# A change to a kernel

A Trainium2 kernel in Tile. Each change is traced through the code before it is run; then its result is given, and at the end why.

## The inputs

From the reference program:

~~~python
D_MODEL = 1024
BATCH = 1
SEQ = 2048
DEPTH = 1
GLA_HEADS = 4
GLA_DK = 64
GLA_DV = 128
GLA_QK_WIDTH = GLA_HEADS * GLA_DK
GLA_WIDTH = GLA_HEADS * GLA_DV
GATE_RANK = 16
GATE_NORMALIZER = 16.0
CHUNK = 64
CONV_WIDTH = D_MODEL // 2
CONV_GROUPS = 8
CONV_K = 3
MIX_WIDTH = GLA_WIDTH + CONV_WIDTH
D_FF = int(math.ceil(8 * D_MODEL / 3 / 256) * 256)
NORM_EPS = 1e-6
COL_Q = GLA_QK_WIDTH
COL_K = GLA_QK_WIDTH
COL_V = GLA_WIDTH
COL_G = GLA_WIDTH
COL_A = GATE_RANK
COL_CB = CONV_WIDTH
COL_CC = CONV_WIDTH
COL_CH = CONV_WIDTH
IN_COLS = COL_Q + COL_K + COL_V + COL_G + COL_A + COL_CB + COL_CC + COL_CH
kernel_name = "hymba_gla_shortconv_block"
_drawn_inputs = setup_inputs
def setup_inputs(seed: int = 0) -> dict:
    key = jax.random.key(seed)
    ks = jax.random.split(key, 16)
    f32 = jnp.float32
    n = lambda k, shape, scale: (jax.random.normal(k, shape, f32) * scale)
    return {
        "x": n(ks[0], (BATCH, SEQ, D_MODEL), 1.0),
        "norm1_g": 1.0 + n(ks[1], (DEPTH, D_MODEL), 0.02),
        "w_in": n(ks[2], (DEPTH, D_MODEL, IN_COLS), D_MODEL ** -0.5),
        "w_gate_up": n(ks[3], (DEPTH, GATE_RANK, GLA_QK_WIDTH), GATE_RANK ** -0.5),
        "b_gate": n(ks[4], (DEPTH, GLA_QK_WIDTH), 0.01),
        "gla_norm_g": 1.0 + n(ks[5], (DEPTH, GLA_DV), 0.02),
        "conv_w": n(ks[6], (DEPTH, CONV_K, CONV_WIDTH), CONV_K ** -0.5),
        "w_out": n(ks[7], (DEPTH, MIX_WIDTH, D_MODEL), MIX_WIDTH ** -0.5),
        "norm2_g": 1.0 + n(ks[8], (DEPTH, D_MODEL), 0.02),
        "w_ffn_gate": n(ks[9], (DEPTH, D_MODEL, D_FF), D_MODEL ** -0.5),
        "w_ffn_up": n(ks[10], (DEPTH, D_MODEL, D_FF), D_MODEL ** -0.5),
        "w_ffn_down": n(ks[11], (DEPTH, D_FF, D_MODEL), D_FF ** -0.5),
        "norm_f_g": 1.0 + n(ks[12], (D_MODEL,), 0.02),
    }
def setup_inputs(seed=0):
    import zlib
    import numpy as np
    out = dict(_drawn_inputs(seed))
    spreads = {}
    factors = {'b_gate': 8.0, 'gla_norm_g': 6.834, 'norm2_g': 4.98, 'norm_f_g': 2.887}
    for name, (base, spread) in spreads.items():
        noise = np.random.default_rng([zlib.crc32(name.encode()), seed]).standard_normal(out[name].shape)
        drawn = base * np.exp(spread * noise) if base else spread * noise
        out[name] = __import__('jax').numpy.asarray(drawn.astype(out[name].dtype))
    for name, factor in factors.items():
        out[name] = (out[name] * factor).astype(out[name].dtype)
    return out
~~~

## The kernel

This version passes the check below.

~~~python
from contextlib import ExitStack
from collections import deque
from itertools import chain
import concourse.bass as bass
import concourse.tile as tile
from concourse import mybir
from concourse._compat import with_exitstack
from concourse.masks import make_identity
F32 = mybir.dt.float32
F32R = mybir.dt.float32r
U32 = mybir.dt.uint32
AF = mybir.ActivationFunctionType
ALU = mybir.AluOpType
PSUM = bass.MemoryType.PSUM
DRAM = bass.MemoryType.DRAM
P = 128
D = 1024
SEQ = 2048
PB = 512
NB = SEQ // PB
KD = D // P
PT = PB // P
HEADS = 4
DFF = 2816
NF = DFF // P
GROUPS = (0, 2, 5, 8)
LAST_GROUP = GROUPS[-1]
EPS = 1e-6
PRODUCTS = [
    ("A11", "B11"), ("S2", "T2"), ("S1", "T1"), ("S3", "T3"),
    ("A12", "B21"), ("A22", "T4"), ("S4", "B22"),
]
LATER = ("T3", "B21", "T4", "B22")
C_G1, C_G2, C_GF, C_BG, C_GN, C_CW = 0, 8, 16, 24, 26, 27
N_SMALL = 39
@with_exitstack
def tile_hymba_block(ctx, tc, x, xt, win, wa, wgu, wout, wffn, wdown, wdown_first, small, out):
    nc = tc.nc
    act, dve, pool, pe = nc.scalar, nc.vector, nc.gpsimd, nc.tensor
    def pool_of(name, bufs, **kw):
        return ctx.enter_context(tc.tile_pool(name=name, bufs=bufs, **kw))
    const = pool_of("const", 1)
    opp = pool_of("opp", 28)
    rawp = pool_of("rawp", 2)
    wqp = pool_of("wqp", 4)
    tp = pool_of("tp", 9)
    tiny = pool_of("tiny", 2)
    ps = pool_of("ps", 8, space=PSUM)
    dram = pool_of("dram", 1, space=DRAM)
    mixing = ExitStack()
    mixer = mixing.enter_context(tc.tile_pool(name="mixer", bufs=1))
    mtiny = mixing.enter_context(tc.tile_pool(name="mtiny", bufs=2))
    bx = [mixing.enter_context(tc.tile_pool(name="bx", bufs=11)), None]
    ident = mixer.tile([P, P], F32, name="ident")
    make_identity(nc, ident)
    ones = const.tile([P, P], F32, name="ones")
    dve.memset(ones[:], 1.0)
    mask = mixer.tile([P, 2, P], F32, name="mask")
    dve.memset(mask[:], 1.0)
    pool.affine_select(
        out=mask[:], in_=mask[:], compare_op=ALU.is_ge, fill=0.0, base=0,
        pattern=[[0, 2], [1, P]], channel_multiplier=-1,
    )
    one_t = ones[:, 0:1]
    sml = const.tile([P, N_SMALL], F32, name="sml")
    nc.sync.dma_start(sml[:], small)
    wgu_sb = mixer.tile([P, 256], F32, name="wgu_sb")
    wa_sb = mixer.tile([P, (KD + 1) * 64], F32R, name="wa_sb")
    dve.memset(wa_sb[:, KD * 64 :].bitcast(F32), 0.0)
    scores = mixer.tile([P, HEADS, P], F32, name="scores")
    dve.memset(scores[:], 0.0)
    carry = mixer.tile([P, HEADS, P], F32, name="carry")
    dve.memset(carry[:], 0.0)
    state = [mixer.tile([P, P], F32, name=f"state{i}") for i in range(2)]
    halo = mixer.tile([P, 4, 2], F32, name="halo")
    dve.memset(halo[:], 0.0)
    def scratch(name, n):
        return [
            [dram.tile([P, PB], F32, name=f"{name}{b}_{i}") for i in range(n)] for b in range(NB)
        ]
    s_kq, s_d, s_v, s_g = scratch("sk", 4), scratch("sd", 2), scratch("sv", 4), scratch("sg", 4)
    s_x1 = scratch("sx", KD)
    s_mix = [[dram.tile([P, 2, PB], F32, name=f"sm{b}_{k}") for k in range(4)] for b in range(NB)]
    s_gla = [dram.tile([P, HEADS, 2, PB], F32, name=f"sgla{b}") for b in range(NB)]
    s_act = [
        [
            {
                n: dram.tile([P, 2, PB], F32, name=f"sa{half}_{m}_{n}")
                for n in ("B11", "B12", "B21", "B22", "T1", "T2", "T3", "T4")
            }
            for m in range(NF // 2)
        ]
        for half in range(2)
    ]
    s_h2 = {n: [dram.tile([P, PB], F32, name=f"sf{n}_{k}") for k in range(4)] for n in LATER}
    s_h2p = {
        n: [dram.tile([P, 2, PB], F32, name=f"sh{n}_{k}") for k in range(4)] for _, n in PRODUCTS
    }
    s_h1 = {
        n: [dram.tile([P, 2, PB], F32, name=f"si{n}_{k}") for k in range(4)] for _, n in PRODUCTS
    }
    s_rb = [dram.tile([P, PB], F32, name=f"srb{b}") for b in range(NB)]
    def col(c):
        return sml[:, c : c + 1]
    def bank(name="mm"):
        return ps.tile([P, PB], F32, name=name, tag="mm")
    def tt(name):
        return tp.tile([P, PB], F32, name=name, tag="t")
    def bt(name, shape=(P, PB)):
        return bx[0].tile(list(shape), F32, name=name, tag="b")
    def load(dst, src):
        return nc.sync.dma_start(dst, src)
    def store(dst, src):
        return nc.sync.dma_start(dst, src)
    last_hi, raw_loads = [], []
    def split(src, hi, lo):
        last_hi[:] = [act.activation(hi, src, AF.Copy)]
        return dve.tensor_tensor(lo, src, hi.bitcast(F32), ALU.subtract)
    def rsqrt(y, v, l, y0):
        act.activation(l, v, AF.Ln)
        act.activation(y0, l, AF.Exp, scale=-0.5)
        dve.tensor_tensor(l, y0, y0, ALU.mult)
        dve.scalar_tensor_tensor(l, l, -0.5, v, ALU.mult, ALU.mult)
        dve.scalar_tensor_tensor(y, l, 1.5, y0, ALU.add, ALU.mult)
    def column_rstd(ssq, n, rb=None):
        rb = ssq if rb is None else rb
        tot = bank("tot")
        pe.matmul(tot[:], ones[:], ssq[:], start=True, stop=True)
        finish_rstd(rb, tot, n)
        return rb
    def finish_rstd(v, tot, n):
        l, y0 = bt("l"), bt("y0")
        dve.tensor_scalar(v[:], tot[:], 1.0 / n, EPS, ALU.mult, ALU.add)
        rsqrt(v[:], v[:], l[:], y0[:])
    background = []
    pace, ahead, hurry = [0], [], []
    def step():
        while background:
            try:
                next(background[0])
                return
            except StopIteration:
                background.pop(0)
    def tick():
        pace[0] += 1
        if pace[0] % 2 == 0 or hurry:
            step()
        elif ahead and pace[0] % 4 == 1:
            next(ahead[0], None)
    def unhurried():
        hurry.clear()
        yield
    def drain_background(until=lambda: False):
        while background and not until():
            step()
    def split_op(src):
        o = opp.tile([P, 2, PB], F32R, name="op", tag="op")
        split(src, o[:, 0, :], o[:, 1, :])
        return o
    def no_operands():
        return {b: [] for _, b in PRODUCTS}
    def combine(src, g, rb, put):
        order = [kj for k in range(4) for kj in ((k, 0), (k, 1), (k + 4, 1), (k + 4, 0))]
        ahead = deque()
        def fetch():
            if order:
                k, j = order.pop(0)
                h = bt("h")
                load(h[:], src(k, j))
                ahead.append((k, j, h))
        def quad():
            k, j, h = ahead.popleft()
            fetch()
            return scaled(col(g + k), rb[j], h)
        fetch()
        fetch()
        for k in range(4):
            b11 = quad()
            put("B11", k, b11)
            yield
            b12, t1 = quad(), bt("t1")
            pool.tensor_tensor(t1[:], b12[:], b11[:], ALU.subtract)
            put("T1", k, t1)
            yield
            b22 = quad()
            pool.tensor_tensor(t1[:], b22[:], t1[:], ALU.subtract)
            put("T2", k, t1)
            yield
            pool.tensor_tensor(b12[:], b22[:], b12[:], ALU.subtract)
            put("T3", k, b12)
            yield
            b21 = quad()
            put("B21", k, b21)
            yield
            pool.tensor_tensor(t1[:], t1[:], b21[:], ALU.subtract)
            put("T4", k, t1)
            yield
            put("B22", k, b22)
            yield
    def build_first(quad, w, later):
        ops = {b: [] for _, b in PRODUCTS}
        h, o = {}, {}
        quarters = ("A11", "A12"), ("A21", "A22")
        los = []
        for j in range(2):
            for r in range(2):
                o[r, j] = bank()
            for k in range(KD):
                with ExitStack() as stack:
                    if len(los) > 1:
                        stack.enter_context(tc.issue_after(los[-2].ins))
                    h[k, j] = quad(k, j)
                x = opp.tile([P, 2, PB], F32R, name="op", tag="op")
                los.append(split(h[k, j][:], x[:, 0, :], x[:, 1, :]))
                if (j, k) == (0, 3):
                    rbs[1] = column_rstd(later, D)
                name = ("B11", "B12")[j] if k < 4 else ("B21", "B22")[j]
                ops.setdefault(name, []).append(x)
                c = slice(k % 4 * P, (k % 4 + 1) * P)
                for r in range(2):
                    q = w[quarters[r][k // 4]]
                    pe.matmul(o[r, j][:], q[:, 0, c], x[:, 0, :], start=k == 0, stop=False)
                    pe.matmul(o[r, j][:], q[:, 0, c], x[:, 1, :], start=False, stop=False)
                    pe.matmul(o[r, j][:], q[:, 1, c], x[:, 0, :], start=False, stop=k == KD - 1)
        for k in range(4):
            t1 = bt("t1")
            b11, b12, b21, b22 = h[k, 0], h[k, 1], h[k + 4, 0], h[k + 4, 1]
            for n, y, a, b in (
                ("T1", t1, b12, b11), ("T2", t1, b22, t1), ("T3", b12, b22, b12), ("T4", t1, t1, b21)
            ):
                pool.tensor_tensor(y[:], a[:], b[:], ALU.subtract)
                ops[n].append(split_op(y[:]))
        return ops, [(r, j, o[r, j], True) for j in range(2) for r in range(2)]
    def weight_quarter(src):
        n = src.shape[-1]
        h = wqp.tile([P, 2, PB], F32R, name="wq", tag="wq")[:, :, 0:n]
        split(src, h[:, 0, :], h[:, 1, :])
        return h
    def raw_weights(src):
        n = src.shape[-1]
        raw = rawp.tile([P, 4 * PB], F32, name="raw", tag="raw")[:, 0 : 4 * n]
        raw = raw.rearrange("p (a n) -> p a n", a=4)
        raw_loads.append(load(raw, src))
        return raw
    def unit_weights(src):
        raw = raw_weights(src)
        n = src.shape[-1]
        a11, a12, a22, a21 = [raw[:, i, :] for i in range(4)]
        s1 = rawp.tile([P, PB], F32, name="s1", tag="s1", bufs=1)[:, 0:n]
        w = {"A11": weight_quarter(a11)}
        pool.tensor_tensor(s1, a21, a22, ALU.add)
        pool.tensor_tensor(a21, a11, a21, ALU.subtract)
        pool.tensor_tensor(a11, s1, a11, ALU.subtract)
        w["S2"] = weight_quarter(a11)
        w["S1"] = weight_quarter(s1)
        w["S3"] = weight_quarter(a21)
        w["A12"] = weight_quarter(a12)
        w["A22"] = weight_quarter(a22)
        pool.tensor_tensor(a12, a12, a11, ALU.subtract)
        w["S4"] = weight_quarter(a12)
        return w
    def product_step(o, w, op, k, first):
        n = len(op)
        c = slice(k * P, (k + 1) * P)
        wh, wl = w[:, 0, c], w[:, 1, c]
        xh, xl = op[k][:, 0, :], op[k][:, 1, :]
        pe.matmul(o[:], wh, xh, start=first and k == 0, stop=False, skip_group_check=True)
        pe.matmul(o[:], wh, xl, start=False, stop=False, skip_group_check=True)
        return pe.matmul(o[:], wl, xh, start=False, stop=k == n - 1, skip_group_check=True)
    def unit(src, ops):
        w = unit_weights(src)
        o = [None] * 7
        def mul(i, bank_of=None):
            o[i] = bank() if bank_of is None else o[bank_of]
            n, m = PRODUCTS[i]
            for k in range(len(ops[m])):
                product_step(o[i], w[n], ops[m], k, bank_of is None)
            tick()
        mul(0)
        p1 = tt("p1")
        act.activation(p1[:], o[0][:], AF.Copy)
        mul(1)
        u2 = tt("u2")
        dve.tensor_tensor(u2[:], o[1][:], p1[:], ALU.add)
        mul(2)
        mul(3, 1)
        dve.tensor_tensor(p1[:], o[1][:], p1[:], ALU.add)
        c22 = tt("c22")
        dve.tensor_tensor(c22[:], o[2][:], p1[:], ALU.add)
        mul(4, 0)
        mul(5)
        dve.tensor_tensor(p1[:], p1[:], o[5][:], ALU.subtract)
        mul(6, 2)
        dve.tensor_tensor(u2[:], u2[:], o[2][:], ALU.add)
        return [(0, 0, o[0], True), (1, 1, c22, False), (1, 0, p1, False), (0, 1, u2, False)]
    def settled(c, in_psum):
        if not in_psum:
            return c
        s = tt("c11")
        act.activation(s[:], c[:], AF.Copy)
        return s
    last_silu = []
    def silu(c, in_psum):
        s = tt("sg") if in_psum else c
        last_silu[:] = [act.activation(s[:], c[:], AF.Silu)]
        return s
    rbs = {}
    def row_stats(b):
        ssq = mtiny.tile([P, PT, 2], F32, name="ssq", tag="ssq")
        for t in range(PT):
            for e in range(2):
                xn = bt("xn")
                r0 = b * PB + t * P
                load(xn[:], x[r0 : r0 + P, e * PB : (e + 1) * PB])
                act.activation(xn[:], xn[:], AF.Square, accum_out=ssq[:, t, e : e + 1])
            yield
        v, l, y0 = [mtiny.tile([P, PT], F32, name=n, tag=n) for n in ("msq", "rl", "ry")]
        dve.tensor_tensor(v[:], ssq[:, :, 0], ssq[:, :, 1], ALU.add)
        dve.tensor_scalar(v[:], v[:], 1.0 / D, EPS, ALU.mult, ALU.add)
        rsqrt(v[:], v[:], l[:], y0[:])
        rb_ps = bank("rb_ps")
        for t in range(PT):
            rep = mtiny.tile([P, P], F32, name="rep", tag="rep")
            dve.tensor_copy(rep[:], v[:, t : t + 1].to_broadcast([P, P]))
            pe.transpose(rb_ps[:, t * P : (t + 1) * P], rep[:], ident[:])
        rb = bt("rb2")
        act.activation(rb[:], rb_ps[:], AF.Copy)
        store(s_rb[b][:], rb[:])
    raws, first_weights, last_load = {}, {}, []
    def first_stats():
        for j in range(2):
            for k in range(KD):
                h = bt("h") if j else tt("h")
                raws[j, k] = h
                last_load[:] = [load(h[:], xt[j, :, k, :])]
            if j == 0:
                raw = raw_weights(win[0])
        ssq = [tiny.tile([P, PB], F32, name="rb2", tag="rb") for _ in range(2)]
        for j in range(2):
            for k in range(KD):
                if k == 0:
                    act.activation(ssq[j][:], raws[j, k][:], AF.Square)
                else:
                    q = opp.tile([P, 2, PB], F32, name="q", tag="op")
                    act.activation(q[:, 0, :], raws[j, k][:], AF.Square)
                    add = pool if j else dve
                    add.tensor_tensor(ssq[j][:], ssq[j][:], q[:, 0, :], ALU.add)
            if j == 0:
                rbs[0] = column_rstd(ssq[0], D)
                for n, i in (("A11", 0), ("A21", 3), ("A12", 1), ("A22", 2)):
                    first_weights[n] = weight_quarter(raw[:, i, :])
        return ssq[1]
    def scaled(g, rb, h):
        dve.scalar_tensor_tensor(h[:], h[:], g, rb[:], ALU.mult, ALU.mult)
        return h
    def gate_weights():
        raw = bt("wa", (P, KD, 32))
        load(raw[:], wa)
        w = wa_sb[:, 0 : KD * 64].rearrange("p (k e c) -> p k e c", e=2, c=32)
        split(raw[:], w[:, :, 0, :], w[:, :, 1, :])
        yield
    def build_h(later):
        def quad(k, j):
            return scaled(col(C_G1 + k), rbs[j], raws[j, k])
        return build_first(quad, first_weights, later)
    def h1_ahead():
        rb = []
        for j in range(2):
            r = tiny.tile([P, PB], F32, name="rb2", tag="rb")
            load(r[:], s_rb[2 + j][:])
            rb.append(r)
        def put(n, k, h):
            hi, lo = [bx[0].tile([P, PB], F32R, name=e, tag="b") for e in ("hi", "lo")]
            split(h[:], hi[:], lo[:])
            for e, y in enumerate((hi, lo)):
                store(s_h1[n][k][:, e, :], y[:].bitcast(F32))
        yield from combine(lambda k, j: xt[2 + j, :, k, :], C_G1, rb, put)
    def load_pairs(src):
        ops = no_operands()
        for _, n in PRODUCTS:
            ops[n] = [load_pair(p) for p in src[n]]
        return ops
    def load_pair(src):
        o = opp.tile([P, 2, PB], F32R, name="op", tag="op")
        load(o[:].bitcast(F32), src[:])
        return o
    def gate(half, ops):
        for j, names in enumerate((("B11", "B21"), ("B11", "T1", "B22"))):
            a = bank("a_ps")
            for i, n in enumerate(names):
                k0 = 4 if n in ("B21", "B22") else 0
                for k in range(4):
                    w = wa_sb[:, (k0 + k) * 64 : (k0 + k) * 64 + P]
                    for e in range(2):
                        pe.matmul(
                            a[:], w, ops[n][k][:, e, :], start=(i, k, e) == (0, 0, 0),
                            stop=i == len(names) - 1 and k == 3 and e == 1,
                            skip_group_check=True,
                        )
            a_sb = bt("a_sb")
            act.activation(a_sb[:], a[:], AF.Copy)
            yield
            yield from forget_gate(2 * half + j, a_sb)
    def forget_gate(b, a_sb):
        em, dn, el = [
            mtiny.tile([P, 2, PT], F32, name=n, tag=n, bufs=4) for n in ("em", "dn", "el")
        ]
        for i in range(2):
            z = bank("z")
            pe.matmul(
                z[:], wgu_sb[0:64, i * P : (i + 1) * P], a_sb[0:64, :], start=True, stop=True
            )
            bg = col(C_BG + i)
            t1, t2 = bt("g1"), bt("g2")
            act.activation(t1[:], z[:], AF.Abs, bias=bg)
            dve.tensor_scalar(t2[:], z[:], bg, 0.0, ALU.add, ALU.min)
            act.activation(t1[:], t1[:], AF.Exp, scale=-1.0)
            act.activation(t1[:], t1[:], AF.Ln, bias=one_t)
            dve.tensor_tensor(t2[:], t2[:], t1[:], ALU.subtract)
            for t in range(PT):
                s = slice(t * P, (t + 1) * P)
                dve.tensor_tensor_scan(t1[:, s], ones[:], t2[:, s], 0.0, ALU.mult, ALU.add)
            bs = t1.rearrange("p (a b) -> p a b", b=P)
            dd = t2.rearrange("p (a b) -> p a b", b=P)
            act.activation(em[:, i, :], bs[:, :, 63], AF.Exp, scale=1.0 / 16.0)
            dve.tensor_tensor(dd, bs, bs[:, :, 63:64].to_broadcast([P, PT, P]), ALU.subtract)
            act.activation(el[:, i, :], dd[:, :, P - 1], AF.Exp, scale=1.0 / 16.0)
            dve.tensor_tensor(dn[:, i, :], em[:, i, :], el[:, i, :], ALU.mult)
            store(s_d[b][i][:], t2[:])
            yield
        decays[b] = em, dn, el
    def in_proj(half, ops, first):
        def units():
            for u in range(12):
                with ExitStack() as stack:
                    if half == 0 and u == 1:
                        stack.enter_context(tc.issue_after(last_load[0].ins))
                    yield first if u == 0 and first else unit(win[u], ops)
        units = units()
        for dst, i0 in ((s_kq, 0), (s_kq, 2), (s_v, 0), (s_v, 2)):
            for r, j, c, p in next(units):
                store(dst[2 * half + j][i0 + r][:], settled(c, p)[:])
        for i0 in (0, 2):
            for r, j, c, p in next(units):
                store(s_g[2 * half + j][i0 + r][:], silu(c, p)[:])
        background.append(gla_half(half))
        for i0 in (0, 2):
            cc = {(r, j): settled(c, p) for r, j, c, p in next(units)}
            ch = {(r, j): c for r, j, c, _ in next(units)}
            for r in range(2):
                i = i0 + r
                for j in range(2):
                    s = tp.tile([P, PB + 2], F32, name="u", tag="t")
                    dve.tensor_tensor(s[:, 2:], ch[r, j][:], cc[r, j][:], ALU.mult)
                    dve.tensor_copy(s[:, 0:2], halo[:, i, :])
                    dve.tensor_copy(halo[:, i, :], s[:, PB : PB + 2])
                    y = cc[r, j]
                    dve.tensor_scalar(y[:], s[:, 0:PB], col(C_CW + i), None, ALU.mult)
                    for n in (1, 2):
                        dve.scalar_tensor_tensor(
                            y[:], s[:, n : n + PB], col(C_CW + 4 * n + i), y[:], ALU.mult, ALU.add
                        )
            for r, j, c, _ in next(units):
                y = cc[r, j]
                dve.tensor_tensor(y[:], c[:], y[:], ALU.mult)
                hi = tp.tile([P, PB], F32R, name="hi", tag="t")
                split(y[:], hi[:], y[:].bitcast(F32R))
                dst = s_mix[2 * half + j][i0 + r]
                store(dst[:, 0, :], hi[:].bitcast(F32))
                store(dst[:, 1, :], y[:])
    def gla_half(half):
        chunks = [(b, t) for b in (2 * half, 2 * half + 1) for t in range(PT)]
        with tc.issue_after(last_silu[0].ins):
            tables = act.preload_act_table_set("natural_log_exp_and_others")
        with tc.issue_after(tables.ins):
            nxt = gla_load(*chunks[0])
        for n, (b, t) in enumerate(chunks):
            cur = nxt
            s = gla_scores(b, t, *cur)
            yield
            if n + 1 < len(chunks):
                nxt = gla_load(*chunks[n + 1])
            o = gla_outputs(b, t, *s)
            yield
            gla_finish(b, t, *o)
            done.add((b, t))
            yield
    decays = {}
    done = set()
    def gla_load(b, t):
        s = slice(t * P, (t + 1) * P)
        kq, e, vt, g = [bt(n, (P, 4, P)) for n in ("kq", "ee", "vt", "gt")]
        for dst, src in ((kq, s_kq[b]), (e[:, 2:4, :], s_d[b]), (vt, s_v[b]), (g, s_g[b])):
            for i, r in enumerate(src):
                load(dst[:, i, :], r[:, s])
        act.activation(e[:, 0:2, :], e[:, 2:4, :], AF.Exp, scale=-1.0 / 16.0)
        act.activation(e[:, 2:4, :], e[:, 2:4, :], AF.Exp, scale=1.0 / 16.0)
        dve.tensor_tensor(kq[:, 0:2, :], kq[:, 0:2, :], e[:, 0:2, :], ALU.mult)
        dve.scalar_tensor_tensor(
            kq[:, 2:4, :], kq[:, 2:4, :], 0.125, e[:, 2:4, :], ALU.mult, ALU.mult
        )
        return kq, e, vt, g
    def gla_scores(b, t, kq, kt, v, g):
        sc = [ps.tile([P, 2, P], F32, name="sc", tag="mm") for _ in range(2)]
        for i in range(2):
            for e in range(2):
                r = slice(64 * e, 64 * e + 64)
                pe.matmul(sc[e][:, i, :], kq[r, i, :], kq[r, 2 + i, :], start=True, stop=True)
        smv = scores.rearrange("p (i e) c -> p e i c", e=2)
        for e in range(2):
            dve.copy_predicated(smv[:, e], mask[:].bitcast(U32), sc[e][:])
        kt_ps = ps.tile([P, 2, P], F32, name="kt_ps", tag="mm")
        for i in range(2):
            pe.transpose(kt_ps[:, i, :], kq[:, i, :], ident[:])
        v_ps = ps.tile([P, HEADS, P], F32, name="v_ps", tag="mm")
        for h in range(HEADS):
            pe.transpose(v_ps[:, h, :], v[:, h, :], ident[:])
        act.activation(kt[:, 0:2, :], kt_ps[:], AF.Copy)
        act.activation(v[:], v_ps[:], AF.Copy)
        if b or t:
            em = decays[b][0]
            for h in range(HEADS):
                i, r = h // 2, slice(64 * (h % 2), 64 * (h % 2) + 64)
                act.activation(carry[r, h, :], state[i][r, :], AF.Copy, scale=em[r, i, t : t + 1])
        return kq, kt, v, g
    def gla_outputs(b, t, kq, kt, v, g):
        first = b == 0 and t == 0
        _, dn, el = decays[b]
        o = ps.tile([P, HEADS, P], F32, name="o_ps", tag="mm")
        for h in range(HEADS):
            pe.matmul(o[:, h, :], scores[:, h, :], v[:, h, :], start=True, stop=first)
            if not first:
                pe.matmul(o[:, h, :], kq[:, 2 + h // 2, :], carry[:, h, :], start=False, stop=True)
        if b < NB - 1 or t < PT - 1:
            kv = ps.tile([P, 2, P], F32, name="kv", tag="mm")
            for i in range(2):
                for e in range(2):
                    pe.matmul(
                        kv[64 * e : 64 * e + 64, i, :], kt[:, i, 64 * e : 64 * e + 64],
                        v[:, 2 * i + e, :], start=True, stop=True,
                    )
            for i in range(2):
                last = el[:, i, t : t + 1]
                if first:
                    dve.tensor_scalar(state[i][:], kv[:, i, :], last, None, ALU.mult)
                else:
                    kvs = mtiny.tile([P, P], F32, name="kvs", tag="kvs")
                    dve.tensor_scalar(kvs[:], kv[:, i, :], last, None, ALU.mult)
                    dve.scalar_tensor_tensor(
                        state[i][:], state[i][:], dn[:, i, t : t + 1], kvs[:], ALU.mult, ALU.add
                    )
        ssq, l, y0 = [mtiny.tile([P, HEADS], F32, name=n, tag=n) for n in ("hsq", "hl", "hy")]
        sq = mtiny.tile([P, P], F32, name="sq", tag="rep")
        for h in range(HEADS):
            act.activation(sq[:], o[:, h, :], AF.Square, accum_out=ssq[:, h : h + 1])
        dve.tensor_scalar(ssq[:], ssq[:], 1.0 / P, EPS, ALU.mult, ALU.add)
        rsqrt(ssq[:], ssq[:], l[:], y0[:])
        osb = bt("osb", (P, HEADS, P))
        rs = ssq[:].rearrange("p (h c) -> p h c", c=1).to_broadcast([P, HEADS, P])
        dve.tensor_tensor(osb[:], o[:], rs, ALU.mult)
        return osb, g
    def gla_finish(b, t, osb, g):
        ot = ps.tile([P, HEADS, P], F32, name="ot", tag="mm")
        for h in range(HEADS):
            pe.transpose(ot[:, h, :], osb[:, h, :], ident[:])
        dve.scalar_tensor_tensor(osb[:], ot[:], col(C_GN), g[:], ALU.mult, ALU.mult)
        split(osb[:], g[:].bitcast(F32R), osb[:].bitcast(F32R))
        for e, y in enumerate((g, osb)):
            store(s_gla[b][:, :, e, t * P : (t + 1) * P], y[:])
    def plain_weights(src, n):
        raw = rawp.tile([P, 4, PB], F32, name="raw", tag="raw")
        load(raw[:, 0:n, :], src)
        for i in range(n):
            h = weight_quarter(raw[:, i, :])
            for k in range(4):
                yield h[:, 0, k * P : (k + 1) * P], h[:, 1, k * P : (k + 1) * P]
    def sum_squares(ssq, y, first):
        if first:
            act.activation(ssq[:], y, AF.Square)
        else:
            q = tt("q")
            act.activation(q[:], y, AF.Square)
            pool.tensor_tensor(ssq[:], ssq[:], q[:], ALU.add)
    def build_mix(half):
        def pair(b, k):
            return load_pair(s_gla[b][:, k] if k < HEADS else s_mix[b][k - HEADS])
        return [[pair(2 * half + j, k) for j in range(2)] for k in range(KD)]
    def out_proj(half, ops, ahead=None, rest=None):
        ssq = []
        ws = chain.from_iterable(plain_weights(wout[u], 4) for u in range(4))
        for d0 in range(0, KD, 2):
            o = {(e, j): bank() for e in range(2) for j in range(2)}
            for k in range(KD):
                for e in range(2):
                    wh, wl = next(ws)
                    for j in range(2):
                        m = ops[k][j]
                        pe.matmul(o[e, j][:], wh, m[:, 0, :], start=k == 0, stop=False)
                        pe.matmul(o[e, j][:], wh, m[:, 1, :], start=False, stop=False)
                    for j in range(2):
                        pe.matmul(
                            o[e, j][:], wl, ops[k][j][:, 0, :], start=False, stop=k == KD - 1
                        )
                if k == 3:
                    ys = {}
                    for e in range(2):
                        for j in range(2):
                            ys[e, j] = tt("y")
                            load(ys[e, j][:], xt[2 * half + j, :, d0 + e, :])
                if half:
                    for _ in range(1 if d0 == KD - 2 else 2):
                        next(rest if d0 == KD - 2 else ahead, None)
                tick()
            if d0 == 0:
                ssq += [
                    tiny.tile([P, PB], F32, name=f"ssx{j}", tag=f"ssx{j}", bufs=1)
                    for j in range(2)
                ]
            for e in range(2):
                for j in range(2):
                    b, dt = 2 * half + j, d0 + e
                    y = ys[e, j]
                    dve.tensor_tensor(y[:], y[:], o[e, j][:], ALU.add)
                    store(s_x1[b][dt][:], y[:])
                    sum_squares(ssq[j], y[:], dt == 0)
        return ssq
    def h2_first(ssq, ops):
        for _ in range(6):
            yield
        rb = []
        for j in range(2):
            rb.append(tiny.tile([P, PB], F32, name="rb2", tag="rb"))
            column_rstd(ssq[j], D, rb[j])
            yield
        def put(n, k, h):
            if n in LATER:
                store(s_h2[n][k][:], h[:])
            else:
                ops[n].append(split_op(h[:]))
        yield from combine(lambda k, j: s_x1[j][k][:], C_G2, rb, put)
    def h2_rest(ops):
        hs = deque()
        order = [(n, k) for n in LATER for k in range(4)]
        def fetch():
            if order:
                n, k = order.pop(0)
                h = bt("h")
                load(h[:], s_h2[n][k][:])
                hs.append((n, h))
        for _ in range(4):
            fetch()
        while hs:
            for _ in range(2):
                n, h = hs.popleft()
                ops[n].append(split_op(h[:]))
                fetch()
            yield
    def h2_ahead(ssq):
        rb = []
        for j in range(2):
            for _ in range(2):
                yield
            rb.append(column_rstd(ssq[j], D))
        def put(n, k, h):
            store_split(s_h2p[n][k], h)
        yield from combine(lambda k, j: s_x1[2 + j][k][:], C_G2, rb, put)
    def load_h2():
        ops, loads = no_operands(), raw_loads[-2]
        for _, n in PRODUCTS:
            for k in range(4):
                o = opp.tile([P, 2, PB], F32R, name="op", tag="op")
                with tc.issue_after(loads.ins):
                    load(o[:].bitcast(F32), s_h2p[n][k][:])
                ops[n].append(o)
        return ops
    def ffn_up(half, ops):
        for m in range(NF // 2):
            us = unit(wffn[2 * m], ops)
            sg = {(r, j): silu(c, p) for r, j, c, p in us}
            for r, j, c, _ in unit(wffn[2 * m + 1], ops):
                s = sg[r, j]
                dve.tensor_tensor(s[:], c[:], s[:], ALU.mult)
            b11, b12, b21, b22 = [sg[r, j] for r in range(2) for j in range(2)]
            t1, t2, t3, t4 = [bt(n) for n in ("t1", "t2", "t3", "t4")]
            for y, p, q in ((t1, b12, b11), (t2, b22, t1), (t3, b22, b12), (t4, t2, b21)):
                pool.tensor_tensor(y[:], p[:], q[:], ALU.subtract)
            values = [("B11", b11), ("B21", b21), ("B22", b22)]
            if half == 1 and m >= LAST_GROUP:
                values.append(("B12", b12))
            values += [("T1", t1), ("T2", t2), ("T3", t3), ("T4", t4)]
            background.insert(0, split_later(s_act[half][m], values))
    def split_later(dst, values):
        for n, y in values:
            store_split(dst[n], y)
            yield
    def store_split(dst, y):
        o = bx[1].tile([P, 2, PB], F32R, name="so", tag="so")
        split(y[:], o[:, 0, :], o[:, 1, :])
        store(dst[:], o[:].bitcast(F32))
    def act_op(half, m, n):
        o = opp.tile([P, 2, PB], F32R, name="op", tag="op")
        load(o[:].bitcast(F32), s_act[half][m][n][:])
        return o
    def ffn_down(half):
        y = {}
        for u, m0 in enumerate(GROUPS):
            ms = range(m0, m0 + (3 if u else 2))
            last = m0 == LAST_GROUP
            if last:
                drain_background()
            ops = {n: [act_op(half, m, n) for m in ms] for _, n in PRODUCTS}
            if u == 0:
                for d in range(KD):
                    pair = opp.tile([P, 2, PB], F32, name="y", tag="op") if d < KD - 1 else None
                    for j in range(2):
                        y[d, j] = bt("y")[:] if pair is None else pair[:, j, :]
                        with tc.issue_after(raw_loads[-1].ins):
                            load(y[d, j], s_x1[2 * half + j][d][:])
            if last and half:
                ssq = [
                    tiny.tile([P, PB], F32, name=f"ssx{j}", tag=f"ssx{j}", bufs=1) for j in range(2)
                ]
            for d0 in range(0, KD, 2):
                src = wdown[4 * u - 4 + d0 // 2] if u else wdown_first[d0 // 2]
                if last and half and d0 == KD - 2:
                    last_unit(src, ops, [act_op(half, m, "B12") for m in ms], y, ssq)
                    break
                for r, j, c, p in unit(src, ops):
                    yy = y[d0 + r, j]
                    eng = dve if p or last and half and r != j else pool
                    eng.tensor_tensor(yy, c[:], yy, ALU.add)
                    if last and half:
                        sum_squares(ssq[j], yy, d0 == 0 and r == j)
                    elif last:
                        store(s_x1[2 * half + j][d0 + r][:], yy)
        if half == 0:
            background.append(finish_later(half))
    def finish_later(half):
        for j in range(2):
            ssq = tiny.tile([P, PB], F32, name="ssx0", tag="ssx0", bufs=1)
            for d in range(KD):
                y = bt("y")
                load(y[:], s_x1[2 * half + j][d][:])
                yield
                sum_squares(ssq, y[:], d == 0)
            yield
            rb = column_rstd(ssq, D)
            for d in range(KD):
                y = bt("y")
                load(y[:], s_x1[2 * half + j][d][:])
                yield
                dve.scalar_tensor_tensor(y[:], y[:], col(C_GF + d), rb[:], ALU.mult, ALU.mult)
                store(out[2 * half + j, :, d, :], y[:])
    def last_unit(src, ops, b12, y, ssq):
        raw = raw_weights(src)
        w = [weight_quarter(raw[:, i, :]) for i in (0, 1, 3, 2)]
        columns = (ops["B11"], ops["B21"]), (b12, ops["B22"])
        with tc.issue_after(last_hi[0].ins):
            act.preload_act_table_set("natural_log_exp_and_others")
        def norm(j, qs):
            tot = bank("tot")
            for i, q in enumerate(qs):
                pe.matmul(tot[:], ones[:], q[:], start=i == 0, stop=i == len(qs) - 1)
            finish_rstd(qs[0], tot, D)
        def scale(j, rb):
            for d in range(KD):
                yy = y[d, j]
                if d % 3 == 1:
                    act.activation(yy, yy, AF.Copy, scale=col(C_GF + d))
                    pool.tensor_tensor(yy, yy, rb[:], ALU.mult)
                else:
                    dve.scalar_tensor_tensor(
                        yy, yy, col(C_GF + d), rb[:], ALU.mult, ALU.mult
                    )
                load(out[2 + j, :, d, :], yy)
        qs = [ssq[:1], ssq[1:]]
        for j in range(2):
            for r in range(2):
                o = bank()
                with ExitStack() as stack:
                    if j or r:
                        stack.enter_context(tc.issue_after(done.ins))
                    for i in range(2):
                        for k in range(len(b12)):
                            done = product_step(o, w[2 * r + i], columns[j][i], k, i == 0)
                yy = y[KD - 2 + r, j]
                dve.tensor_tensor(yy, o[:], yy, ALU.add)
                q = tt("q")
                act.activation(q[:], yy, AF.Square)
                qs[j].append(q)
                if j and not r:
                    norm(0, qs[0])
        norm(1, qs[1])
        for j in range(2):
            scale(j, qs[j][0])
    act.preload_act_table_set("natural_log_exp_and_others")
    later = first_stats()
    load(wgu_sb[:], wgu)
    ops, first = build_h(later)
    hurry.append(True)
    background.extend(
        [gate_weights(), gate(0, ops), row_stats(2), row_stats(3), unhurried(), h1_ahead()]
    )
    in_proj(0, ops, first)
    drain_background(lambda: len(background) < 2)
    ops = load_pairs(s_h1)
    background.append(gate(1, ops))
    in_proj(1, ops, None)
    drain_background(lambda: (1, PT - 1) in done)
    ssq = out_proj(0, build_mix(0))
    drain_background(lambda: (3, PT - 1) in done)
    h2 = no_operands()
    ssq = out_proj(1, build_mix(1), h2_first(ssq, h2), h2_rest(h2))
    ahead.append(h2_ahead(ssq))
    mixing.close()
    bx[:] = [
        ctx.enter_context(tc.tile_pool(name=n, bufs=bufs, reuse_waits="tile"))
        for n, bufs in (("fx", 11), ("fo", 3))
    ]
    for half in range(2):
        ffn_up(half, load_h2() if half else h2)
        ffn_down(half)
    drain_background()
_INS = ["x", "xt", "win", "wa", "wgu", "wout", "wffn", "wdown", "wdown_first", "small"]
_OUTS = [((NB, P, KD, PB), "float32")]
def _layout(i):
    import numpy as np
    c = np.ascontiguousarray
    x = np.asarray(i["x"])[0]
    w = np.asarray(i["w_in"])[0]
    q, k, v, g, a = 0, 256, 512, 1024, 1536
    cb, cc, ch = 1552, 2064, 2576
    def tiles(m, c0):
        return m[:, c0 : c0 + P].reshape(-1, P, P)
    def unit(m, c0, c1):
        t0, t1 = tiles(m, c0), tiles(m, c1)
        quads = [t0[:4], t0[4:], t1[4:], t1[:4]]
        return np.stack(quads).transpose(2, 0, 1, 3).reshape(P, 4, PB)
    win = [unit(w, s, s + P) for s in (k, q, v, v + 256, g, g + 256)]
    for i0 in (0, 256):
        win += [unit(w, s + i0, s + i0 + P) for s in (cc, ch, cb)]
    wa = np.zeros((P, KD, 32), w.dtype)
    wa[:, :, :16] = w[:, a : a + 16].reshape(KD, P, 16).transpose(1, 0, 2)
    wgu = np.zeros((4, 32, 256), w.dtype)
    wgu[:, :16] = np.asarray(i["w_gate_up"])[0]
    wg, wu = np.asarray(i["w_ffn_gate"])[0], np.asarray(i["w_ffn_up"])[0]
    ff = []
    for m in range(NF // 2):
        ff += [unit(s, 2 * m * P, (2 * m + 1) * P) for s in (wg, wu)]
    def stream(m, n, group):
        t = np.stack([tiles(m, d * P) for d in range(KD)])
        t = t.reshape(KD // group, group, -1, P, P).transpose(0, 2, 1, 3, 4).reshape(n, 16, P, P)
        return t.transpose(0, 2, 1, 3).reshape(n, P, 4, PB)
    wd = np.asarray(i["w_ffn_down"])[0]
    def down(m0, n):
        us = []
        for d0 in range(0, KD, 2):
            t0, t1 = [tiles(wd, (d0 + e) * P)[2 * m0 : 2 * (m0 + n)] for e in range(2)]
            us.append(np.stack([t0[0::2], t0[1::2], t1[1::2], t1[0::2]]))
        return np.stack(us).transpose(0, 3, 1, 2, 4).reshape(-1, P, 4, n * P)
    small = np.concatenate(
        [
            np.asarray(i["norm1_g"])[0].reshape(8, P),
            np.asarray(i["norm2_g"])[0].reshape(8, P),
            np.asarray(i["norm_f_g"]).reshape(8, P),
            np.asarray(i["b_gate"])[0].reshape(2, P),
            np.asarray(i["gla_norm_g"])[0].reshape(1, P),
            np.asarray(i["conv_w"])[0].reshape(12, P),
        ]
    ).T
    return {
        "x": c(x),
        "xt": c(x.reshape(NB, PB, KD, P).transpose(0, 3, 2, 1)),
        "win": c(np.stack(win)),
        "wa": wa,
        "wgu": wgu.reshape(P, 256),
        "wout": c(stream(np.asarray(i["w_out"])[0], 4, 2)),
        "wffn": c(np.stack(ff)),
        "wdown": c(np.concatenate([down(m0, 3) for m0 in (2, 5, 8)])),
        "wdown_first": c(down(0, 2)),
        "small": c(small),
    }
def kernel(**inputs):
    import numpy as _np
    import concourse.bacc as _bacc
    import concourse.tile as _tile
    from concourse import mybir as _mybir
    from concourse.bass_utils import run_bass_kernel_spmd as _run
    nc = _bacc.Bacc("TRN2", target_bir_lowering=False, num_devices=1)
    given = _layout(inputs)
    arrays, args = {}, []
    for name in _INS:
        a = given[name]
        arrays[f"in_{name}_dram"] = a
        args.append(
            nc.dram_tensor(
                f"in_{name}_dram", a.shape, _mybir.dt.from_np(a.dtype), kind="ExternalInput"
            ).ap()
        )
    for i, (shape, dtype) in enumerate(_OUTS):
        dt = _mybir.dt.from_np(_np.dtype(dtype))
        args.append(nc.dram_tensor(f"out_{i}_dram", shape, dt, kind="ExternalOutput").ap())
    with _tile.TileContext(nc, schedule_with_timeline_sim=True) as tc:
        tile_hymba_block(tc, *args)
    r = _run(nc, [arrays], core_ids=[0])
    o = r.results[0]["out_0_dram"]
    return o.transpose(0, 3, 2, 1).reshape(1, SEQ, D)
~~~

## The check

Each version is built for the chip and then run in the instruction-level simulator with its race detector on. The run must end, and the outputs must be finite and agree with the reference within bounds. A version can fail by a data race, a semaphore race, a deadlock, NaN or inf, wrong values, a read of memory that it has not written, or a refusal by the build. The simulator fills memory that was never written with NaN and refuses most reads of bytes that still belong to an earlier tile. Tile gives a tile its slot at its first write; tiles of one tag take their slots in the order in which the code first writes them, while other ready work may be reordered; a deadlock over slots is found when the kernel is built.

## Change 1, to the kernel above

~~~diff
--- before.py
+++ after.py
@@ -27,10 +27,10 @@
 LAST_GROUP = GROUPS[-1]
 EPS = 1e-6
 PRODUCTS = [
-    ("A11", "B11"), ("S2", "T2"), ("S1", "T1"), ("S3", "T3"),
-    ("A12", "B21"), ("A22", "T4"), ("S4", "B22"),
+    ("A11", "B11"), ("S1", "T1"), ("S2", "T2"), ("S4", "B22"),
+    ("S3", "T3"), ("A12", "B21"), ("A22", "T4"),
 ]
-LATER = ("T3", "B21", "T4", "B22")
+LATER = ("B22", "T3", "B21", "T4")
 C_G1, C_G2, C_GF, C_BG, C_GN, C_CW = 0, 8, 16, 24, 26, 27
 N_SMALL = 39
 @with_exitstack
@@ -192,7 +192,7 @@
             b21 = quad()
             put("B21", k, b21)
             yield
-            pool.tensor_tensor(t1[:], t1[:], b21[:], ALU.subtract)
+            pool.tensor_tensor(t1[:], b21[:], t1[:], ALU.subtract)
             put("T4", k, t1)
             yield
             put("B22", k, b22)
@@ -226,7 +226,7 @@
             t1 = bt("t1")
             b11, b12, b21, b22 = h[k, 0], h[k, 1], h[k + 4, 0], h[k + 4, 1]
             for n, y, a, b in (
-                ("T1", t1, b12, b11), ("T2", t1, b22, t1), ("T3", b12, b22, b12), ("T4", t1, t1, b21)
+                ("T1", t1, b12, b11), ("T2", t1, b22, t1), ("T3", b12, b22, b12), ("T4", t1, b21, t1)
             ):
                 pool.tensor_tensor(y[:], a[:], b[:], ALU.subtract)
                 ops[n].append(split_op(y[:]))
@@ -251,13 +251,13 @@
         pool.tensor_tensor(s1, a21, a22, ALU.add)
         pool.tensor_tensor(a21, a11, a21, ALU.subtract)
         pool.tensor_tensor(a11, s1, a11, ALU.subtract)
+        w["S1"] = weight_quarter(s1)
         w["S2"] = weight_quarter(a11)
-        w["S1"] = weight_quarter(s1)
+        pool.tensor_tensor(s1, a12, a11, ALU.subtract)
+        w["S4"] = weight_quarter(s1)
         w["S3"] = weight_quarter(a21)
         w["A12"] = weight_quarter(a12)
         w["A22"] = weight_quarter(a22)
-        pool.tensor_tensor(a12, a12, a11, ALU.subtract)
-        w["S4"] = weight_quarter(a12)
         return w
     def product_step(o, w, op, k, first):
         n = len(op)
@@ -269,30 +269,34 @@
         return pe.matmul(o[:], wl, xh, start=False, stop=k == n - 1, skip_group_check=True)
     def unit(src, ops):
         w = unit_weights(src)
-        o = [None] * 7
-        def mul(i, bank_of=None):
-            o[i] = bank() if bank_of is None else o[bank_of]
+        def mul(i, o=None):
+            first = o is None
+            o = bank() if first else o
             n, m = PRODUCTS[i]
             for k in range(len(ops[m])):
-                product_step(o[i], w[n], ops[m], k, bank_of is None)
+                product_step(o, w[n], ops[m], k, first)
             tick()
-        mul(0)
-        p1 = tt("p1")
-        act.activation(p1[:], o[0][:], AF.Copy)
-        mul(1)
-        u2 = tt("u2")
-        dve.tensor_tensor(u2[:], o[1][:], p1[:], ALU.add)
-        mul(2)
-        mul(3, 1)
-        dve.tensor_tensor(p1[:], o[1][:], p1[:], ALU.add)
-        c22 = tt("c22")
-        dve.tensor_tensor(c22[:], o[2][:], p1[:], ALU.add)
-        mul(4, 0)
-        mul(5)
-        dve.tensor_tensor(p1[:], p1[:], o[5][:], ALU.subtract)
-        mul(6, 2)
-        dve.tensor_tensor(u2[:], u2[:], o[2][:], ALU.add)
-        return [(0, 0, o[0], True), (1, 1, c22, False), (1, 0, p1, False), (0, 1, u2, False)]
+            return o
+        def copied(name, o):
+            t = tt(name)
+            act.activation(t[:], o[:], AF.Copy)
+            return t
+        def plus(t, o):
+            dve.tensor_tensor(t[:], o[:], t[:], ALU.add)
+            return t
+        oa = mul(0)
+        c11 = copied("c11", oa)
+        ob = mul(1)
+        c22 = copied("c22", ob)
+        mul(2, oa)
+        c12 = copied("c12", oa)
+        mul(3, ob)
+        plus(c12, ob)
+        mul(4, oa)
+        plus(c22, oa)
+        plus(c11, mul(5))
+        mul(6, oa)
+        return [(0, 1, c12, False), (1, 1, c22, False), (0, 0, c11, False), (1, 0, oa, True)]
     def settled(c, in_psum):
         if not in_psum:
             return c
@@ -682,7 +686,7 @@
                 dve.tensor_tensor(s[:], c[:], s[:], ALU.mult)
             b11, b12, b21, b22 = [sg[r, j] for r in range(2) for j in range(2)]
             t1, t2, t3, t4 = [bt(n) for n in ("t1", "t2", "t3", "t4")]
-            for y, p, q in ((t1, b12, b11), (t2, b22, t1), (t3, b22, b12), (t4, t2, b21)):
+            for y, p, q in ((t1, b12, b11), (t2, b22, t1), (t3, b22, b12), (t4, b21, t2)):
                 pool.tensor_tensor(y[:], p[:], q[:], ALU.subtract)
             values = [("B11", b11), ("B21", b21), ("B22", b22)]
             if half == 1 and m >= LAST_GROUP:
@@ -730,7 +734,7 @@
                     eng = dve if p or last and half and r != j else pool
                     eng.tensor_tensor(yy, c[:], yy, ALU.add)
                     if last and half:
-                        sum_squares(ssq[j], yy, d0 == 0 and r == j)
+                        sum_squares(ssq[j], yy, d0 == 0 and r == 0)
                     elif last:
                         store(s_x1[2 * half + j][d0 + r][:], yy)
         if half == 0:
~~~

### Trace

1. The hunks in the diff's order.
- `PRODUCTS`: order becomes A11·B11, S1·T1, S2·T2, S4·B22, S3·T3, A12·B21, A22·T4. It drives `no_operands`, `load_pairs`, `load_h2` and the loads in `ffn_down` (tag `op`, 28 slots).
- `LATER`: B22 first; read by `s_h2`, `put` and `h2_rest`.
- `combine`, `build_first`, `ffn_up`: T4 becomes B21 − T2.
- `unit_weights`: S1 is split before S2, and S4 is built in `s1` instead of `a12` (tags `s1`, `wq`).
- `unit`: two running banks `oa`, `ob` plus one for product 5; tiles c11, c22, c12 (tag `t`, 9 slots); the result in PSUM is now (1,0).
- `ffn_down`: the first-square flag becomes `r == 0`.

2. Is the algebra right? The weights give S1=A21+A22, S2=S1−A11, S3=A11−A21, S4=A12−S2. The data give T1=B12−B11, T2=B22−T1, T3=B22−B12.
- `oa = mul(0)` is P1=A11·B11, copied to c11. `ob = mul(1)` is S1·T1, copied to c22.
- `mul(2, oa)` gives U2=P1+S2·T2, copied to c12. `mul(3, ob)` makes `ob` S1·T1+S4·B22, and `plus(c12, ob)` gives U2+S1T1+S4B22, which is C12.
- `mul(4, oa)` gives U3=U2+S3T3; `plus(c22, oa)` gives S1T1+U3, which is C22.
- `plus(c11, mul(5))` gives A11B11+A12B21, which is C11.
- `mul(6, oa)` adds A22·(B21−T2), giving C21=U3−A22(T2−B21). The labels (0,1), (1,1), (0,0), (1,0) in the returned list match.

3. Did every producer of T4 change sign? There are three. In `combine`, t1 holds T2 at that point, and `pool.tensor_tensor(t1[:], b21[:], t1[:], ALU.subtract)` gives B21−T2. It feeds `s_h1`, `s_h2` and `s_h2p`. In `build_first` the tuple ("T4", t1, b21, t1) follows T2 in t1. In `ffn_up`, (t4, b21, t2) feeds `s_act`. `gate` reads only B11, B21, T1 and B22, and `last_unit` only the plain blocks and B12. No old sign remains.

4. Weight slots. `s1` holds S1, is read by `weight_quarter(s1)`, then rewritten as `a12 - a11`, where `a11` is already S2: that is S4. Could the rewrite overtake the split's reads? It is the same tile, so the tracked write-after-read closes it. `a12` now stays untouched until `w["A12"]`. The splits write `wq` as A11, S1, S2, S4, S3, A12, A22, exactly the consumption order. The fifth, S3, needs A11's slot, freed by product 0; the sixth needs S1's, freed by product 1; the seventh needs S2's, freed by product 2. No product waits for a quarter behind one that depends on it. With n=256 or 384, both `s1` and the raw views are cut to n.

5. PSUM flags. `first = o is None` gives `start` only on the first matmul of `oa`, `ob` and the product-5 bank. Each reuse passes start False, so it adds where the bits are set. Bits survive ACT and DVE reads and a `stop`: the Trainium skill's PSUM page says `last_mm` has no observable effect and that a synchronised read within a group is allowed. All products cover the full [128, 512], so every bit is set. `bank()` hands `oa`, `ob` and product 5 different banks, and no other `start` lands in them while they live.

6. Bank conflicts. While PE fills `ob`, ACT reads `oa`, another bank. `mul(2, oa)` must wait for the c11 copy, `mul(3, ob)` for the c22 copy, `mul(4, oa)` for the c12 copy and `mul(6, oa)` for `plus(c22, oa)`. Each pair shares one tile, so Tile orders it. A unit uses three banks where it used four, so pressure on the 8 falls.

7. Operand legality. `plus` has one PSUM input and one SBUF input on VectorE. In `ffn_down`, could GpSimd meet PSUM? Only (1,0) is in PSUM, its p is True, and `eng = dve if p or ...` sends it to VectorE. The other three are SBUF tiles. `settled` and `silu` take a new tile when p is set, otherwise work on c in place. Pool writes of T4 with the output on the second input are plain elementwise operations on the same addresses.

8. Slots of `t`. In the conv part, cc has 4 tiles and ch has 3 plus a bank: 7. The first `u` takes the 8th and the second the 9th; the third can take ch(0,0), freed by its multiply. The last unit has cc 4, c's 3, and `hi` as 8th and 9th, freed by stores.
In `ffn_up`, three old gate tiles wait for background splits (b12 goes after T1 and T3). Adding c11, c22, c12 and `sg` makes 7, and the second unit's c11 and c22 make 9. Its c12 is the 10th. Seven ticks of the first unit gave at least three steps, each a split of b11, b21 or b22, so a slot is freed by already written work.
For half 1, m=9 and m=10, four are old: after unit one there are 8, the next c11 is the 9th, and c22 and c12 need two freed; at least three splits have been written. The splits use tag `so`, not `t`, so no circle forms. c12 is now born one product earlier than the old c22, and the count still holds.

9. Tick count. Seven `mul` calls remain, 14 ticks per m, 7 even ones, matching 7 values in `split_later`. So the stores of `s_act` stay ahead of the group loads as written, and the last group drains first. `h2_first` needs 6+2+28 resumptions, and one more to end, against 48 calls on `ahead`, so `s_h2[B22]`, written last for each k, is complete before `h2_rest` loads it first.

10. `opp` slots. In `out_proj(1)`, 16 mix pairs and 12 of B11, T1, T2 fill 28. `h2_rest` adds two per k in the last d0, each pair following the k whose mix pairs finished. Reordering `LATER` does not alter that count. In the last group, 21 operands plus 7 y pairs make 28; the three B12 loads take T operands freed after d0=4, since `last_unit` reads no T.

11. First squares. At d0=0 the order is (0,1), (1,1), (0,0), (1,0). `r == 0` writes `ssq[1]` at (0,1) before (1,1) adds, and `ssq[0]` at (0,0) before (1,0) adds. The old `r == j` would have read `ssq[1]` uninitialised at (1,1)... checked again: at (0,1) it would have added first, so the change is needed, and it is made. No unwritten read remains.

12. Ordering handles. `last_silu[0]` is now the silu of (1,0), written before `gla_half` starts. `raw_loads` keeps its count per unit. Neither edge points at later work.

13. Weighing. The riskiest new access is the repeated accumulation in `oa` around three reads; the tile dependencies, with `first` False on reuse, close it. The slot counts show no circle, though the scheduler's own choices are not fully visible. The rounding changes only by where fp32 sums are formed. The forecast is a pass.

Verdict before the run: it passes the check (chance of passing: 91 in 100).

### Result

The version passed the check.

## Why change 1 passed

A near version read memory that it had not written, or went out of bounds:

~~~text
RuntimeError: Attempt to read data for sbuf tensor ssx1_17549 (id: 2408) accessed memory that's potentially conflicting with
  - ssx1_6858 (line 620, id: 878)
~~~

From that version to this one:

~~~diff
--- before.py
+++ after.py
@@ -735,5 +735,5 @@
                     eng.tensor_tensor(yy, c[:], yy, ALU.add)
                     if last and half:
-                        sum_squares(ssq[j], yy, d0 == 0 and r == j)
+                        sum_squares(ssq[j], yy, d0 == 0 and r == 0)
                     elif last:
                         store(s_x1[2 * half + j][d0 + r][:], yy)
~~~

The fragile place is the `ssx1` accumulator in the last group of `ffn_down(1)`. `sum_squares` overwrites `ssq` only when `first` is true; otherwise it adds on `pool` to what is there. The old `unit` returned (0,0), (1,1), (1,0), (0,1), so `r == j` named the first tile of each j. The new one returns (0,1), (1,1), (0,0), (1,0). With `d0 == 0 and r == 0`, `ssq[1]` is written at (0,1) before (1,1) adds, and `ssq[0]` at (0,0) before (1,0) adds.

The near version differs only in `r == j`. Its first j=1 tile is (0,1), where the flag is false, so the add reads the fresh `ssx1` unwritten. Its one slot still held an earlier tile of that tag, likely one from `out_proj`, the only other place that makes `ssx1`. The message names exactly such a pair, `ssx1_17549` against `ssx1_6858`. At (1,1) the flag would then have overwritten the sum, losing the square of (0,1) (not run). The deciding rule, that each accumulator's first visit in the returned order must overwrite, comes from the code; the refused read comes from the message and the stated check.

On a chip. No chip run of this version is shown, and a pass in the simulator leaves that open.

The trace in hindsight. The forecast was right. Step 11 decided it, by walking the new order per j. Its words "would have read `ssq[1]` uninitialised at (1,1)" are false: under `r == j`, (1,1) overwrites and the bad read is at (0,1), as the same step then states. Step 9 says "matching 7 values in `split_later`"; in half 1 with m from 8 to 10 there are 8, since `B12` is appended. `drain_background()` before the last group's loads covers the remainder. The counts of three banks, four `wq` slots, 36 yields against 48 calls and 28 `op` slots recount correctly. The pass settles the slot doubts of steps 8 and 10 for the build, and step 13's accumulation in `oa` in the simulator only.

To carry over. When a change reorders the list a helper returns, check each caller whose overwrite-or-add flag depends on position, and walk the new order once per accumulator to see that its first visit overwrites.
